# A change to a kernel

A Trainium2 kernel in raw Bass. Each change is traced through the code before it is run; then its result is given, and at the end why.

## The inputs

From the reference program:

~~~python
D_MODEL = 2048
BATCH = 1
SEQ = 512
DEPTH = 1
CHUNK = 64
Q_BLOCK = 128
N_MIXERS = 3
N_HEADS = 4
HEAD_DIM = 256
ATTN_WIDTH = N_HEADS * HEAD_DIM
DIFF_QK_DIM = HEAD_DIM // 2
D_FF = -(-8 * D_MODEL // (3 * 256)) * 256
RMS_EPS = 1e-6
DIFF_EPS = 1e-5
ALIBI_MAX_EXP = 8.0
HI = lax.Precision.HIGHEST
kernel_name = "chunk_causal_hybrid_fox_stickbreak_diffattn"
_drawn_inputs = setup_inputs
def setup_inputs(seed: int = 0) -> dict:
    key = jax.random.key(seed)
    keys = jax.random.split(key, 20)
    D, H, A = D_MODEL, N_HEADS, ATTN_WIDTH
    n_fox = len(range(0, DEPTH, N_MIXERS))
    n_sb = len(range(1, DEPTH, N_MIXERS))
    n_diff = len(range(2, DEPTH, N_MIXERS))
    def nrm(i, shape, scale):
        return jax.random.normal(keys[i], shape, jnp.float32) * scale
    return {
        "x": nrm(0, (BATCH, SEQ, D), 1.0),
        "norm_mix": 1.0 + nrm(1, (DEPTH, D), 0.02),
        "fox_w_in": nrm(2, (n_fox, D, 3 * A + H), D ** -0.5),
        "fox_b_f": 2.0 + nrm(3, (n_fox, H), 0.5),
        "fox_w_out": nrm(4, (n_fox, A, D), A ** -0.5),
        "sb_w_in": nrm(5, (n_sb, D, 3 * A), D ** -0.5),
        "sb_w_out": nrm(6, (n_sb, A, D), A ** -0.5),
        "diff_w_in": nrm(7, (n_diff, D, 3 * A), D ** -0.5),
        "diff_lambda_q1": nrm(8, (n_diff, DIFF_QK_DIM), 0.1),
        "diff_lambda_k1": nrm(9, (n_diff, DIFF_QK_DIM), 0.1),
        "diff_lambda_q2": nrm(10, (n_diff, DIFF_QK_DIM), 0.1),
        "diff_lambda_k2": nrm(11, (n_diff, DIFF_QK_DIM), 0.1),
        "diff_subln": 1.0 + nrm(12, (n_diff, HEAD_DIM), 0.02),
        "diff_w_out": nrm(13, (n_diff, A, D), A ** -0.5),
        "norm_ffn": 1.0 + nrm(14, (DEPTH, D), 0.02),
        "ffn_w_gate_up": nrm(15, (DEPTH, D, 2 * D_FF), D ** -0.5),
        "ffn_w_down": nrm(16, (DEPTH, D_FF, D), D_FF ** -0.5),
        "final_norm": 1.0 + nrm(17, (D,), 0.02),
    }
def setup_inputs(seed=0):
    import zlib
    import numpy as np
    out = dict(_drawn_inputs(seed))
    spreads = {}
    factors = {'norm_mix': 4.331, 'norm_ffn': 4.0, 'final_norm': 2.822}
    for name, (base, spread) in spreads.items():
        noise = np.random.default_rng([zlib.crc32(name.encode()), seed]).standard_normal(out[name].shape)
        drawn = base * np.exp(spread * noise) if base else spread * noise
        out[name] = __import__('jax').numpy.asarray(drawn.astype(out[name].dtype))
    for name, factor in factors.items():
        out[name] = (out[name] * factor).astype(out[name].dtype)
    return out
~~~

## The kernel

This version passes the check below. Parts that the changes do not touch are left out, as marked.

~~~python
from contextlib import ExitStack
import concourse.bass as bass
from concourse import mybir
F32 = mybir.dt.float32
F32R = mybir.dt.float32r
ALU = mybir.AluOpType
ACT = mybir.ActivationFunctionType
AX = mybir.AxisListType.X
P = 128
SLAB = 2048
RAW = 3
RING = 2
BANK = 512
RMS_EPS = 1e-6
FLT_MAX = 3.4028234e38
QK, VV = 4, 2
PER_HEAD = QK + VV
PASSES = ((0, 0), (0, 1), (1, 0))
class At:
    def __init__(self, off, per=0, i=0):
        assert per % (RAW * RING) == 0
        self.off, self.per, self.i = off, per, i
        self.raw, self.ring = off % RAW, off % RING
    def count(self, more=0):
        return self.per * self.i + (self.off + more)
    def landed(self):
        return (16 * (self.per // RAW)) * self.i + 16 * (self.off // RAW + 1)
    def plus(self, j):
        return At(self.off + j, self.per, self.i)
def fox_layer(nc, x, norm_mix, w_in, b_f, w_out, norm_ffn, w_gu, w_down, norm_out, out):
    _, S, D = x.shape
    H = b_f.shape[1]
    A = w_out.shape[1]
    HD = A // H
    F = w_down.shape[1]
    NT, ND = S // P, D // P
    NH = HD // P
    NK = A // P
    NC = D // BANK
    OWN = (3, 2)
    G = 4
    GROUPS = F // P // G
    FFN = 3 * G
    SCALE = HD ** -0.5
    FIRST_WO = PER_HEAD * H
    FIRST_FFN = FIRST_WO + 2 * NC
    SLABS = FIRST_FFN + FFN * GROUPS
    TRI = NT * (NT + 1) // 2 * P
    assert S == BANK and ND * P == SLAB and NC == NT == G == 4 and NH == 2 and GROUPS * G * P == F
    assert FIRST_FFN % RING == 0 and SCALE == 2.0 ** -4
    p_at = [tb * (tb + 1) // 2 * P for tb in range(NT)]
    pt_at = {0: (0, 0), 1: (1, 0), 3: (1, 3 * P), 2: (2, 0)}
    pt_cols = [BANK, BANK, 2 * P]
    PT_BANKS = len(pt_cols)
# ... lines 55 to 60 left out
    with ExitStack() as ctx:
        def sb(name, shape, dt=F32):
            return ctx.enter_context(nc.sbuf_tensor(name, shape, dt))
        def sem(name):
            return ctx.enter_context(nc.semaphore(name))
        def f32(ap):
            return ap.bitcast(F32)
        hT = [sb(f"hT_{n}", [P, ND, S], F32R) for n in ("hi", "lo")]
        split = [sb(f"split_{n}", [P, RING, SLAB], F32R) for n in ("hi", "lo")]
        raw = sb("raw", [P, RAW, SLAB])
        oT = [sb(f"oT_{n}", [P, NK, S], F32R) for n in ("hi", "lo")]
        tmp = sb("tmp", [P, 4, BANK])
        ident = sb("ident", [P, P])
        bound = sb("bound", [P, P])
        with nc.sbuf_tensor("xres", [P, NT, D], F32) as xres, nc.sbuf_tensor("gain", [P, D], F32) as gain:
            pass
        qk = [[sb(f"{w}T_{n}", [P, NH, S], F32R) for n in ("hi", "lo")] for w in "qk"]
        v = [sb(f"v_{n}", [P, NT, HD], F32R) for n in ("hi", "lo")]
        pT = [sb(f"pT_{n}", [P, TRI], F32R) for n in ("hi", "lo")]
        vT = sb("vT", [P, NH, S])
        decay_t = sb("decay_t", [P, S], F32R)
        decay_s = sb("decay_s", [P, S], F32R)
        decay_h = sb("decay_h", [P, S], F32R)
        rows = sb("rows", [P, H, 4])
        row_of = sb("row_of", [P, 8])
        head_of = sb("head_of", [P, H])
        wf = sb("wf", [P, ND, H])
        bf_all = sb("bf_all", [P, H])
        bf = sb("bf", [P, 1])
        half = sb("half", [P, 1])
        sumsq = sb("sumsq", [P, NT, NC])
        pairs = sb("pairs", [P, 2])
        var = sb("var", [P, NT])
        rstd = sb("rstd", [P, NT])
        negmax = sb("negmax", [P, NT])
        rowsum = sb("rowsum", [P, NT])
        rinv = sb("rinv", [P, NT])
        warm = f32(decay_s[:])
        ps = ctx.enter_context(nc.psum_tensor("ps", [P, 8, BANK], F32))
        PROJ = (0, 1)
        PVB = (2, 3)
        GATE = PVB[0]
        SC = (4, 5, 6, 7)
        YB = ((0, 1, 7, 4), (2, 3, 5, 6))
        GU = ((2, 3), (0, 1))
        x_in = [sem(f"x_in{i}") for i in range(NT)]
        gain_in = sem("gain_in")
        wf_in = sem("wf_in")
        bf_in = sem("bf_in")
        raw_in = [sem(f"raw_in{i}") for i in range(RAW)]
        out_done = sem("out_done")
        hi_ready = sem("hi_ready")
        lo_ready = sem("lo_ready")
        slab_used = sem("slab_used")
        const_set = sem("const_set")
        sq_done = sem("sq_done")
        stat = sem("stat")
        var_step = sem("var_step")
        rstd_ready = sem("rstd_ready")
        h_ready = sem("h_ready")
        scaled = sem("scaled")
        h_pool = sem("h_pool")
        weighted = sem("weighted")
        out_act = sem("out_act")
        out_dve = sem("out_dve")
        h_turned = sem("h_turned")
        hT_hi = sem("hT_hi")
        hT_done = sem("hT_done")
        pad_hi = sem("pad_hi")
        pad_lo = sem("pad_lo")
        warmed = sem("warmed")
        f_done = sem("f_done")
        gate_v = sem("gate_v")
        gate_s = sem("gate_s")
        qk_hi = sem("qk_hi")
        qk_done = sem("qk_done")
        v_taken = sem("v_taken")
        decay_ready = sem("decay_ready")
        s_done = sem("s_done")
        masked = sem("masked")
        max_ready = sem("max_ready")
        exp_done = sem("exp_done")
        inv_ready = sem("inv_ready")
        p_ready = sem("p_ready")
        vt_done = sem("vt_done")
        v_hi = sem("v_hi")
        v_ready = sem("v_ready")
        pt_done = sem("pt_done")
        pt_hi = sem("pt_hi")
        pt_ready = sem("pt_ready")
        pv_done = sem("pv_done")
        o_hi = sem("o_hi")
        o_ready = sem("o_ready")
        y_done = sem("y_done")
        added = sem("added")
        silu_done = sem("silu_done")
        a_done = sem("a_done")
        a_hi = sem("a_hi")
        a_ready = sem("a_ready")
        block = ctx.enter_context(nc.Block())
        def tmp_row(tb):
            return tmp[:, :, :].rearrange("p a b -> p (a b)")[:, p_at[tb]:p_at[tb] + (tb + 1) * P]
        def pad(part):
            return oT[0][:, part * 4:(part + 1) * 4, :].rearrange("p a b -> p (a b)").rearrange(
                "p (k n) -> p k n", n=P)
        def own_chunks(norm, tb, q):
            return NT * sum(OWN[:norm]) + OWN[norm] * tb + q + 1
        def shared_chunks(norm, tb, q):
            return NT * (norm * NC - sum(OWN[:norm])) + (NC - OWN[norm]) * tb + q - OWN[norm] + 1
        def wait_normalised(eng, norm, tb, q):
            if q < OWN[norm]:
                eng.wait_ge(h_ready, own_chunks(norm, tb, q))
            else:
                eng.wait_ge(h_pool, shared_chunks(norm, tb, q))
        DOWN = [(cb, tb) for cb in range(NC) for tb in range(NT)]
        LAST_DOWN = DOWN[:NT * (NC - 2)] + [(2, 0), (2, 1), (3, 0), (3, 1), (2, 2), (3, 2), (2, 3), (3, 3)]
        def nth(cb, tb, last=True):
            return (LAST_DOWN if last else DOWN).index((cb, tb)) + 1
        def down_bank(cb, tb, last):
            return (PROJ + PVB)[tb] if last and cb == NC - 1 else SC[tb]
        def finish_before(cb, tb, finish):
            at = LAST_DOWN.index((cb, tb))
            if at and LAST_DOWN[at - 1][0] == NC - 1:
                finish(LAST_DOWN[at - 1][1])
            if at == len(LAST_DOWN) - 1:
                finish(tb)
        def squared(cb, tb):
            return NT + NT * NC + nth(cb, tb)
        def weighed(cb, tb):
            return [at for at in LAST_DOWN if at[0] < NC - 1].index((cb, tb)) + 1
        def y(tb, cb):
            return xres[:, tb, cb * BANK:(cb + 1) * BANK]
        def turned(norm, tb, q):
            if norm == 0:
                return (PROJ + PVB if tb == 1 else SC)[q], (0, 0, 1, 3)[tb] * NC + q - NC + 1 if tb > 1 else 0
            return YB[0][q], NT * NC * norm + (tb - 1) * NC + q + 1 if tb else 0
        def wait_used(eng, at):
            n = at.off
            if n < FIRST_WO:
                eng.wait_ge(slab_used, at.per * at.i + (n + 1))
            elif n < FIRST_FFN:
                cb, second = divmod(n - FIRST_WO, 2)
                if second:
                    eng.wait_ge(y_done, NT * (cb + 1))
                else:
                    eng.wait_ge(slab_used, FIRST_WO + cb + 1)
            else:
                j = n - FIRST_FFN
                if j < 2 * G:
                    eng.wait_ge(slab_used, (2 * G) * at.i + (FIRST_WO + NC + j + 1))
                else:
                    eng.wait_ge(y_done, (NT * NC) * at.i + (NT * NC + NT * (j - 2 * G + 1)))
        def slab(parts, at, part, tile, cols):
            return parts[part][:, at.ring, tile * cols:(tile + 1) * cols]
        @block.sync
        def _(sp):
            def load(at, view, source, first=False):
                if not first:
                    sp.wait_ge(lo_ready, at.count(1 - RAW))
                sp.dma_start(view, source).then_inc(raw_in[at.raw], 16)
            def tile_of(at, cols):
                return raw[:, at.raw, :].rearrange("p (k n) -> p k n", n=cols)
            def load_head(h):
                at = At(0, PER_HEAD, h)
                for j in range(PER_HEAD):
                    a = at.plus(j)
                    col = h * HD + ((j // NH) * A + (j % NH) * P)
                    load(a, tile_of(a, P), w_in_v[:, :, bass.ds(col, P)],
                         first=isinstance(h, int) and j < RAW)
            for tb in range(NT):
                sp.dma_start(xres[:, tb, :], x_v[:, tb, :]).then_inc(x_in[tb], 16)
                if tb == 0:
                    sp.dma_start(gain[:], norm_mix.rearrange("a d -> (a d)").partition_broadcast(P)
                                 ).then_inc(gain_in, 16)
                if tb == 1:
                    with nc.allow_non_contiguous_dma(reason="the gate's four columns"):
                        sp.dma_start(wf[:], w_in_v[:, :, 3 * A:3 * A + H]).then_inc(wf_in, 16)
            sp.dma_start(bf_all[:], b_f.rearrange("a h -> (a h)").partition_broadcast(P)).then_inc(bf_in, 16)
            load_head(0)
            with sp.Fori(1, H) as h:
                load_head(h)
            for j in range(2 * NC):
                a = At(FIRST_WO + j)
                cb, kt = j // 2, (j % 2) * (NK // 2)
                load(a, tile_of(a, BANK), w_out_v[:, kt:kt + NK // 2, cb * BANK:(cb + 1) * BANK])
            with sp.Fori(0, GROUPS) as g:
                at = At(FIRST_FFN, FFN, g)
                for j in range(2 * G):
                    a = at.plus(j)
                    load(a, tile_of(a, P), w_gu_v[:, :, bass.ds(g * (G * P) + ((j // 2) * P + (j % 2) * F), P)])
                for cb in range(NC):
                    a = at.plus(2 * G + cb)
                    load(a, tile_of(a, BANK), w_down_v[:, bass.ds(g * G, G), cb * BANK:(cb + 1) * BANK])
            for tb in range(NT):
                for q, ready, count in ((1, out_act, 1), (3, out_dve, 1), (0, out_dve, 2), (2, out_act, 2)):
                    sp.wait_ge(ready, 2 * tb + count)
                    sp.dma_start(out_v[:, tb, q * BANK:(q + 1) * BANK], y(tb, q)).then_inc(out_done, 16)
            sp.wait_ge(out_done, 16 * NT * NC)
        @block.gpsimd
        def _(pool):
            nc.gpsimd.memset(warm, 0.0).then_inc(const_set, 1)
            nc.gpsimd.memset(half[:], -0.5).then_inc(const_set, 1)
            nc.gpsimd.memset(ident[:], 0.0).then_inc(const_set, 1)
            nc.gpsimd.memset(bound[:], FLT_MAX).then_inc(const_set, 1)
            nc.gpsimd.memset(rows[:], 0.0).then_inc(const_set, 1)
            pool.wait_ge(const_set, 5)
            nc.gpsimd.affine_select(out=ident[:], in_=ident[:], compare_op=ALU.not_equal, fill=1.0, base=0,
                                    pattern=[[-1, P]], channel_multiplier=1).then_inc(const_set, 1)
            for part in range(2):
                nc.gpsimd.memset(oT[0][:, part * 4:(part + 1) * 4, :].bitcast(F32), 0.0).then_inc(const_set, 1)
            nc.gpsimd.affine_select(out=bound[:], in_=bound[:], compare_op=ALU.is_ge, fill=-FLT_MAX, base=0,
                                    pattern=[[-1, P]], channel_multiplier=1).then_inc(const_set, 1)
            nc.gpsimd.affine_select(out=rows[:], in_=rows[:], compare_op=ALU.not_equal, fill=1.0, base=0,
                                    pattern=[[-32, H], [-1, 4]], channel_multiplier=1).then_inc(const_set, 1)
            steps = 0
            def step(ins):
                nonlocal steps
                steps += 1
                ins.then_inc(var_step, 1)
                pool.wait_ge(var_step, steps)
            for norm in range(2):
                for tb in range(NT):
                    v1 = var[:, tb:tb + 1]
                    if norm == 0:
                        pool.wait_ge(sq_done, tb + 1)
                        total = sumsq[:, tb, 0:1]
                    else:
                        pool.wait_ge(sq_done, NT + NT * NC * norm - NT + tb + 1)
                        step(nc.gpsimd.tensor_tensor(out=pairs[:], in0=sumsq[:, tb, 0:2], in1=sumsq[:, tb, 2:4],
                                                     op=ALU.add))
                        step(nc.gpsimd.tensor_tensor(out=v1, in0=pairs[:, 0:1], in1=pairs[:, 1:2], op=ALU.add))
                        total = v1
                    step(nc.gpsimd.tensor_scalar(v1, total, 1.0 / D, RMS_EPS, ALU.mult, ALU.add))
                    nc.gpsimd.tensor_tensor(out=rstd[:, tb:tb + 1], in0=v1, in1=half[:],
                                            op=ALU.pow).then_inc(rstd_ready, 1)
                    if tb == 0:
                        pool.wait_ge(gain_in, 16 * (norm + 1))
                    for q in range(OWN[norm], NC):
                        pool.wait_ge(scaled, shared_chunks(norm, tb, q))
                        nc.gpsimd.tensor_tensor(out=tmp[:, q, :], in0=tmp[:, q, :],
                                                in1=gain[:, q * BANK:(q + 1) * BANK],
                                                op=ALU.mult).then_inc(h_pool, 1)
            pool.wait_ge(gain_in, 16 * 3)
            for cb, tb in LAST_DOWN:
                v1 = var[:, tb:tb + 1]
                pool.wait_ge(sq_done, squared(cb, tb))
                if cb < NC - 1:
                    nc.gpsimd.tensor_tensor(out=y(tb, cb), in0=y(tb, cb), in1=gain[:, cb * BANK:(cb + 1) * BANK],
                                            op=ALU.mult).then_inc(weighted, 1)
                if cb == NC - 2:
                    step(nc.gpsimd.tensor_tensor(out=v1, in0=sumsq[:, tb, 0:1], in1=sumsq[:, tb, 1:2], op=ALU.add))
                    step(nc.gpsimd.tensor_tensor(out=v1, in0=v1, in1=sumsq[:, tb, 2:3], op=ALU.add))
                    step(nc.gpsimd.tensor_scalar(v1, v1, 1.0 / D, RMS_EPS, ALU.mult, ALU.add))
                if cb == NC - 1:
                    step(nc.gpsimd.tensor_scalar(v1, sumsq[:, tb, 3:4], 1.0 / D, v1, ALU.mult, ALU.add))
                    nc.gpsimd.tensor_tensor(out=rstd[:, tb:tb + 1], in0=v1, in1=half[:],
                                            op=ALU.pow).then_inc(rstd_ready, 1)
        CONSTS = 10
        @block.scalar
        def _(act):
            def split_hi(at, first=False):
                act.wait_ge(raw_in[at.raw], at.landed())
                if not first:
                    wait_used(act, at.plus(-RING))
                nc.scalar.activation(split[0][:, at.ring, :], raw[:, at.raw, :], ACT.Copy).then_inc(hi_ready, 1)
            def take_hT(norm, tb, chunks=range(NC)):
                for q in chunks:
                    act.wait_ge(h_turned, 4 * NT * norm + 4 * tb + q + 1)
                    nc.scalar.activation(hT[0][:, 4 * q:4 * q + 4, tb * P:(tb + 1) * P],
                                         ps[:, turned(norm, tb, q)[0], :].rearrange("p (c t) -> p c t", t=P),
                                         ACT.Copy).then_inc(hT_hi, 1)
            def scale(norm, tb):
                act.wait_ge(rstd_ready, NT * norm + tb + 1)
                for q in range(OWN[norm], NC):
                    if tb:
                        act.wait_ge(h_turned, 4 * NT * norm + 4 * tb + q - 3)
                    nc.scalar.activation(tmp[:, q, :], y(tb, q), ACT.Copy,
                                         scale=rstd[:, tb:tb + 1]).then_inc(scaled, 1)
            def softmax(h):
                for tb in range(NT):
                    act.wait_ge(max_ready, NT * h + (tb + 1))
                    nc.scalar.activation(tmp_row(tb), ps[:, SC[tb], 0:(tb + 1) * P], ACT.Exp,
                                         bias=negmax[:, tb:tb + 1],
                                         accum_out=rowsum[:, tb:tb + 1]).then_inc(exp_done, 1)
            def take_v(h):
                for b in range(2):
                    act.wait_ge(vt_done, 2 * h + (b + 1))
                    nc.scalar.activation(v[0][:, 2 * b:2 * b + 2, :],
                                         ps[:, PVB[b], :].rearrange("p (t d) -> p t d", d=HD),
                                         ACT.Copy).then_inc(v_hi, 1)
            def take_pT(h):
                for b in range(PT_BANKS):
                    act.wait_ge(pt_done, PT_BANKS * h + (b + 1))
                    nc.scalar.activation(pT[0][:, b * BANK:b * BANK + pt_cols[b]], ps[:, SC[b], 0:pt_cols[b]],
                                         ACT.Copy).then_inc(pt_hi, 1)
            def take_o(h):
                for d in range(NH):
                    act.wait_ge(pv_done, NH * h + (d + 1))
                    nc.scalar.activation(oT[0][:, h * NH + d, :], ps[:, PVB[d], :], ACT.Copy).then_inc(o_hi, 1)
            def take_qk(h, at, j):
                wait_used(act, at.plus(j))
                nc.scalar.activation(qk[j // NH][0][:, j % NH, :], ps[:, PROJ[j % 2], :], ACT.Copy,
                                     scale=SCALE if j < NH else 1.0).then_inc(qk_hi, 1)
            def head(at, h, before=None):
                fresh = before is None
# ... lines 366 to 387 left out
            def square_x(tb):
                act.wait_ge(x_in[tb], 16)
                if tb >= 2:
                    act.wait_ge(sq_done, tb - 1)
                nc.scalar.activation(oT[1][:, NC * (tb % 2):NC * (tb % 2) + NC, :],
                                     xres[:, tb, :].rearrange("p (c n) -> p c n", n=BANK),
                                     ACT.Square, accum_out=sumsq[:, tb, 0:1]).then_inc(sq_done, 1)
            square_x(0)
            scale(0, 0)
            take_hT(0, 0, range(0, NC // 2))
            square_x(1)
            take_hT(0, 0, range(NC // 2, NC))
            act.wait_ge(wf_in, 16)
            act.wait_ge(const_set, CONSTS)
            for r in range(4):
                nc.scalar.activation(pad(0)[:, :, r::32], wf[:], ACT.Copy).then_inc(pad_hi, 1)
            scale(0, 1)
            take_hT(0, 1)
            square_x(2)
            square_x(3)
            scale(0, 2)
            split_hi(At(0), first=True)
            take_hT(0, 2)
            scale(0, 3)
            take_hT(0, 3)
            split_hi(At(1), first=True)
            act.wait_ge(gate_v, 1)
            nc.scalar.activation(tmp[:, 1, :], tmp[:, 0, :], ACT.Abs).then_inc(gate_s, 1)
            act.wait_ge(gate_s, 1)
            nc.scalar.activation(tmp[:, 2, :], tmp[:, 1, :], ACT.Exp, scale=-1.0).then_inc(gate_s, 1)
            act.wait_ge(gate_s, 2)
            nc.scalar.activation(tmp[:, 3, :], tmp[:, 2, :], ACT.Ln, bias=1.0).then_inc(gate_s, 1)
            head(At(0, PER_HEAD, 0), 0)
            with act.Fori(1, H) as h:
                head(At(0, PER_HEAD, h), h, before=h - 1)
            wo = At(FIRST_WO)
            split_hi(wo.plus(1))
            softmax(H - 1)
            take_v(H - 1)
            take_pT(H - 1)
            take_o(H - 1)
            act.wait_ge(pv_done, NH * H)
            act.wait_ge(pt_ready, PT_BANKS * H)
            for cb in range(NC):
                act.dma_start(xres[:, :, cb * BANK:(cb + 1) * BANK],
                              x_v[:, :, cb * BANK:(cb + 1) * BANK]).then_inc(x_in[cb], 16)
            act.dma_start(gain[:], norm_ffn.rearrange("a d -> (a d)").partition_broadcast(P)).then_inc(gain_in, 16)
            def square(count, cb, tb, scratch):
                act.wait_ge(added, count)
                nc.scalar.activation(scratch, y(tb, cb),
                                     ACT.Square, accum_out=sumsq[:, tb, cb:cb + 1]).then_inc(sq_done, 1)
            split_hi(wo.plus(2))
            for cb in range(NC - 1):
                for tb in range(NT):
                    square(NT * cb + tb + 1, cb, tb, ps[:, YB[cb % 2][tb], :])
                split_hi(wo.plus(2 * cb + 3))
                if cb < NC - 2:
                    split_hi(wo.plus(2 * cb + 4))
            last = NC - 1
            for tb in range(NT):
                if tb == NT - 1:
                    split_hi(wo.plus(2 * NC))
                square(NT * last + tb + 1, last, tb, ps[:, YB[last % 2][tb], :])
                if tb == NT - 1:
                    split_hi(wo.plus(2 * NC + 1))
                    scale(1, tb)
                if tb:
                    take_hT(1, tb - 1)
                if tb < NT - 1:
                    scale(1, tb)
            take_hT(1, NT - 1)
            wait_normalised(act, 1, NT - 1, OWN[1] - 1)
            wait_normalised(act, 1, NT - 1, NC - 1)
            act.dma_start(gain[:], norm_out.partition_broadcast(P)).then_inc(gain_in, 16)
            def finish(tb):
                act.wait_ge(rstd_ready, NT * 2 + tb + 1)
                for cb in (1, 2):
                    act.wait_ge(weighted, weighed(cb, tb))
                    nc.scalar.activation(y(tb, cb), y(tb, cb), ACT.Copy,
                                         scale=rstd[:, tb:tb + 1]).then_inc(out_act, 1)
            def ffn(g, last=False):
                at = At(FIRST_FFN, FFN, g)
                for f in range(G):
                    wait_used(act, at.plus(2 * f))
                    nc.scalar.activation(tmp[:, f % 2, :], ps[:, GU[f % 2][0], :], ACT.Silu).then_inc(silu_done, 1)
                    split_hi(at.plus(2 * f + 2))
                    act.wait_ge(a_done, G * g + (f + 1))
                    nc.scalar.activation(oT[0][:, f, :], tmp[:, 2 + f % 2, :], ACT.Copy).then_inc(a_hi, 1)
                    split_hi(at.plus(2 * f + 3))
                if not last:
                    for cb in range(NC):
                        split_hi(at.plus(2 * G + 2 + cb))
                    return
                for cb, tb in LAST_DOWN:
                    if cb < NC - 2 and tb == 0:
                        split_hi(at.plus(2 * G + 2 + cb))
                    if cb:
                        act.wait_ge(sq_done, squared(cb - 1, tb))
                    square(NT * NC * GROUPS + nth(cb, tb), cb, tb, tmp[:, tb, :])
                    finish_before(cb, tb, finish)
            with act.Fori(0, GROUPS - 1) as g:
                ffn(g)
            ffn(GROUPS - 1, last=True)
        @block.vector
        def _(dve):
            def split_lo(at):
                dve.wait_ge(hi_ready, at.count(1))
                nc.vector.tensor_tensor(split[1][:, at.ring, :], raw[:, at.raw, :],
                                        f32(split[0][:, at.ring, :]), ALU.subtract).then_inc(lo_ready, 1)
            def take_hT(norm, tb):
                for q in range(4):
                    n = 4 * NT * norm + 4 * tb + q
                    dve.wait_ge(hT_hi, n + 1)
                    nc.vector.tensor_tensor(hT[1][:, 4 * q:4 * q + 4, tb * P:(tb + 1) * P],
                                            ps[:, turned(norm, tb, q)[0], :].rearrange("p (c t) -> p c t", t=P),
                                            f32(hT[0][:, 4 * q:4 * q + 4, tb * P:(tb + 1) * P]),
                                            ALU.subtract).then_inc(hT_done, 1)
            def normalise(norm, tb):
                dve.wait_ge(rstd_ready, NT * norm + tb + 1)
                if tb == 0:
                    dve.wait_ge(gain_in, 16 * (norm + 1))
                for q in range(OWN[norm]):
                    if tb:
                        dve.wait_ge(h_turned, 4 * NT * norm + 4 * tb + q - 3)
                    nc.vector.scalar_tensor_tensor(tmp[:, q, :], y(tb, q),
                                                   rstd[:, tb:tb + 1], gain[:, q * BANK:(q + 1) * BANK],
                                                   ALU.mult, ALU.mult).then_inc(h_ready, 1)
            def softmax(h):
                for tb in range(NT):
                    dve.wait_ge(s_done, NT * h + (tb + 1))
                    diag = ps[:, SC[tb], tb * P:(tb + 1) * P]
                    nc.vector.tensor_tensor(diag, diag, bound[:], ALU.min).then_inc(masked, 1)
                    dve.wait_ge(masked, NT * h + (tb + 1))
                    nc.vector.reduce_max(negmax[:, tb:tb + 1], ps[:, SC[tb], 0:(tb + 1) * P], AX,
                                         negate=True).then_inc(max_ready, 1)
                for tb in range(NT):
                    dve.wait_ge(exp_done, NT * h + (tb + 1))
                    nc.vector.reciprocal(rinv[:, tb:tb + 1], rowsum[:, tb:tb + 1]).then_inc(inv_ready, 1)
                    dve.wait_ge(inv_ready, NT * h + (tb + 1))
                    nc.vector.tensor_scalar(tmp_row(tb), tmp_row(tb), rinv[:, tb:tb + 1], None,
                                            ALU.mult).then_inc(p_ready, 1)
            def take_v(h):
                for b in range(2):
                    dve.wait_ge(v_hi, 2 * h + (b + 1))
                    nc.vector.tensor_tensor(v[1][:, 2 * b:2 * b + 2, :],
                                            ps[:, PVB[b], :].rearrange("p (t d) -> p t d", d=HD),
                                            f32(v[0][:, 2 * b:2 * b + 2, :]), ALU.subtract).then_inc(v_ready, 1)
            def take_pT(h):
                for b in range(PT_BANKS):
                    at = slice(b * BANK, b * BANK + pt_cols[b])
                    dve.wait_ge(pt_hi, PT_BANKS * h + (b + 1))
                    nc.vector.tensor_tensor(pT[1][:, at], ps[:, SC[b], 0:pt_cols[b]], f32(pT[0][:, at]),
                                            ALU.subtract).then_inc(pt_ready, 1)
            def take_o(h):
                for d in range(NH):
                    dve.wait_ge(o_hi, NH * h + (d + 1))
                    nc.vector.tensor_tensor(oT[1][:, h * NH + d, :], ps[:, PVB[d], :],
                                            f32(oT[0][:, h * NH + d, :]), ALU.subtract).then_inc(o_ready, 1)
            def take_qk(h, j):
                dve.wait_ge(qk_hi, QK * h + (j + 1))
                hi, lo = (part[:, j % NH, :] for part in qk[j // NH])
                nc.vector.scalar_tensor_tensor(lo, ps[:, PROJ[j % 2], :], SCALE if j < NH else 1.0, f32(hi),
                                               ALU.mult, ALU.subtract).then_inc(qk_done, 1)
            def head(at, h, head_col, before=None):
# ... lines 552 to 617 left out
                                           ALU.add).then_inc(gate_v, 1)
            nc.vector.scalar_tensor_tensor(decay_s[:], logs, row_of[:, 7:8], z, ALU.mult,
                                           ALU.add).then_inc(gate_v, 1)
            dve.wait_ge(gate_v, 10)
            head(At(0, PER_HEAD, 0), 0, head_of[:, 0:1])
            with dve.Fori(1, H) as h:
                head(At(0, PER_HEAD, h), h, head_of[:, bass.ds(h, 1)], before=h - 1)
            wo = At(FIRST_WO)
            split_lo(wo.plus(1))
            softmax(H - 1)
            take_v(H - 1)
            take_pT(H - 1)
            take_o(H - 1)
            def add(count, cb, bank, tb):
                dve.wait_ge(y_done, count)
                part = y(tb, cb)
                nc.vector.tensor_tensor(part, ps[:, bank, :], part, ALU.add).then_inc(added, 1)
            split_lo(wo.plus(2))
            for cb in range(NC - 1):
                dve.wait_ge(x_in[cb], 32)
                for tb in range(NT):
                    add(NT * cb + tb + 1, cb, YB[cb % 2][tb], tb)
                split_lo(wo.plus(2 * cb + 3))
                if cb < NC - 2:
                    split_lo(wo.plus(2 * cb + 4))
            cb = NC - 1
            dve.wait_ge(x_in[cb], 32)
            for tb in range(NT):
                if tb == NT - 1:
                    split_lo(wo.plus(2 * NC))
                add(NT * cb + tb + 1, cb, YB[cb % 2][tb], tb)
                if tb == NT - 1:
                    normalise(1, tb)
                    split_lo(wo.plus(2 * NC + 1))
                if tb:
                    take_hT(1, tb - 1)
                if tb < NT - 1:
                    normalise(1, tb)
            take_hT(1, NT - 1)
            def finish(tb):
                dve.wait_ge(rstd_ready, NT * 2 + tb + 1)
                dve.wait_ge(gain_in, 16 * 3)
                nc.vector.scalar_tensor_tensor(y(tb, NC - 1), y(tb, NC - 1), rstd[:, tb:tb + 1],
                                               gain[:, (NC - 1) * BANK:NC * BANK],
                                               ALU.mult, ALU.mult).then_inc(out_dve, 1)
                dve.wait_ge(weighted, tb + 1)
                nc.vector.tensor_scalar(y(tb, 0), y(tb, 0), rstd[:, tb:tb + 1], None,
                                        ALU.mult).then_inc(out_dve, 1)
            def ffn(g, last=False):
                at = At(FIRST_FFN, FFN, g)
                for f in range(G):
                    split_lo(at.plus(2 * f + 2))
                    dve.wait_ge(silu_done, G * g + (f + 1))
                    wait_used(dve, at.plus(2 * f + 1))
                    a = tmp[:, 2 + f % 2, :]
                    nc.vector.tensor_tensor(a, ps[:, GU[f % 2][1], :], tmp[:, f % 2, :],
                                            ALU.mult).then_inc(a_done, 1)
                    dve.wait_ge(a_hi, G * g + (f + 1))
                    nc.vector.tensor_tensor(oT[1][:, f, :], a, f32(oT[0][:, f, :]),
                                            ALU.subtract).then_inc(a_ready, 1)
                    split_lo(at.plus(2 * f + 3))
                for cb, tb in LAST_DOWN if last else DOWN:
                    add((NT * NC) * g + (NT * NC + nth(cb, tb, last)), cb, down_bank(cb, tb, last), tb)
                    if last:
                        finish_before(cb, tb, finish)
                    if tb == NT - 1 and not (last and cb >= NC - 2):
                        split_lo(at.plus(2 * G + 2 + cb))
            with dve.Fori(0, GROUPS - 1) as g:
                ffn(g)
            ffn(GROUPS - 1, last=True)
        @block.tensor
        def _(pe):
            def products(bank, stationary, moving, tiles, first=True, last=True):
                for t in tiles:
                    for sp, mp in PASSES:
                        ins = nc.tensor.matmul(bank, stationary(sp, t), moving(mp, t),
                                               start=first and t == tiles[0] and (sp, mp) == PASSES[0],
                                               stop=last and t == tiles[-1] and (sp, mp) == PASSES[-1])
                return ins
            def turn(norm, tb):
                for q in range(4):
                    bank, used = turned(norm, tb, q)
                    wait_normalised(pe, norm, tb, q)
                    if used:
                        pe.wait_ge(hT_done, used)
                    for c in range(4):
                        ins = nc.tensor.transpose(ps[:, bank, c * P:(c + 1) * P],
                                                  tmp[:, q, c * P:(c + 1) * P], ident[:])
                    ins.then_inc(h_turned, 1)
            ALL = slice(0, S)
            EARLY, LATE = slice(0, S // 2), slice(S // 2, S)
            def project(at, bank, tokens=ALL, tiles=range(ND)):
                pe.wait_ge(lo_ready, at.count(1))
                return products(ps[:, bank, tokens], lambda part, k: slab(split, at, part, k, P),
                                lambda part, k: hT[part][:, k, tokens], tiles, first=tiles[0] == 0,
                                last=tiles[-1] == ND - 1)
            def scores(h):
                pe.wait_ge(decay_ready, h + 1)
                pe.wait_ge(qk_done, QK * h + QK)
                for tb in range(NT):
                    t, keys = slice(tb * P, (tb + 1) * P), (tb + 1) * P
                    bank = ps[:, SC[tb], 0:keys]
                    products(bank, lambda part, d: qk[0][part][:, d, t], lambda part, d: qk[1][part][:, d, 0:keys],
                             range(NH), last=False)
                    nc.tensor.matmul(bank, decay_t[:, t], decay_h[:, 0:keys], start=False,
                                     stop=True).then_inc(s_done, 1)
            def turn_v(h):
                pe.wait_ge(v_taken, VV * h + VV)
                for b in range(2):
                    for tb in (2 * b, 2 * b + 1):
                        for d in range(NH):
                            col = (tb % 2) * HD + d * P
                            ins = nc.tensor.transpose(ps[:, PVB[b], col:col + P], vT[:, d, tb * P:(tb + 1) * P],
                                                      ident[:])
                    ins.then_inc(vt_done, 1)
            def turn_p(h):
                pe.wait_ge(p_ready, NT * h + NT)
                for b in range(PT_BANKS):
                    for s in (s for s in pt_at if pt_at[s][0] == b):
                        for tb in range(s, NT):
                            col = pt_at[s][1] + (tb - s) * P
                            ins = nc.tensor.transpose(ps[:, SC[b], col:col + P],
                                                      tmp_row(tb)[:, s * P:(s + 1) * P], ident[:])
                    ins.then_inc(pt_done, 1)
            def weigh_v(h):
                pe.wait_ge(v_ready, 2 * h + 2)
                for n, s in enumerate(pt_at):
                    b, col = pt_at[s]
                    pe.wait_ge(pt_ready, PT_BANKS * h + (b + 1))
                    for d in range(NH):
                        ins = products(ps[:, PVB[d], s * P:S], lambda part, k: v[part][:, k, d * P:(d + 1) * P],
                                       lambda part, k: pT[part][:, b * BANK + col:b * BANK + col + S - k * P],
                                       [s], first=n == 0, last=n == NT - 1)
                        if n == NT - 1:
                            ins.then_inc(pv_done, 1)
# ... lines 753 to 768 left out
            def stay_warm(n):
                for _ in range(n):
                    ins = nc.tensor.matmul(ps[:, PROJ[0], :], warm[:, 0:P], warm, start=True, stop=True)
                ins.then_inc(warmed, 1)
            padded = [pad(0), pad(1)]
            def gate(tokens, tiles):
                return products(ps[:, GATE, tokens], lambda part, k: padded[part][:, k, :],
                                lambda part, k: hT[part][:, k, tokens], tiles, first=tiles[0] == 0,
                                last=tiles[-1] == ND - 1)
# ... lines 778 to 801 left out
            def mix(cb, tb, tiles, first=False, last=False):
                at = wo.plus(2 * cb)
                return products(ps[:, YB[cb % 2][tb], :], lambda part, k: oT[part][:, k, tb * P:(tb + 1) * P],
                                lambda part, k: slab(split, at.plus(k // 4), part, k % 4, BANK),
                                tiles, first=first, last=last)
# ... lines 807 to 824 left out
            def half(cb, part, tb):
                pe.wait_ge(lo_ready, wo.plus(2 * cb + part).count(1))
                if part == 0 and cb >= 2:
                    pe.wait_ge(sq_done, NT + NT * (cb - 2) + tb + 1)
                ins = mix(cb, tb, range(4 * part, 4 * part + 4), first=part == 0, last=part == 1)
                if part == 1:
                    ins.then_inc(y_done, 1)
                elif tb == NT - 1:
                    ins.then_inc(slab_used, 1)
# ... lines 834 to 837 left out
            for tb, part in ((0, 0), (1, 0), (0, 1), (1, 1), (2, 0), (2, 1), (3, 0), (3, 1)):
                if part == 1 and tb == 2:
                    turn(1, 0)
                half(NC - 1, part, tb)
                if part == 1 and tb == 2:
                    turn(1, 1)
            turn(1, 2)
            def ffn(g, first=False, last=False):
                at = At(FIRST_FFN, FFN, g)
                if first:
# ... lines 848 to 854 left out
                    project(at.plus(1), 3, LATE).then_inc(slab_used, 1)
                for f in range(1 if first else 0, G):
                    if f >= 2:
                        pe.wait_ge(a_ready, G * g + (f - 1))
                    for up in range(2):
                        project(at.plus(2 * f + up), GU[f % 2][up]).then_inc(slab_used, 1)
                def down(cb, tb, tiles, start=True, stop=True):
                    a = at.plus(2 * G + cb)
                    return products(ps[:, down_bank(cb, tb, last), :], lambda part, k: oT[part][:, k, tb * P:(tb + 1) * P],
                                    lambda part, k: slab(split, a, part, k, BANK), tiles, first=start, last=stop)
                def bank_free(cb, tb):
                    before = NT * NC + nth(cb - 1, tb, last) if cb else nth(NC - 1, tb, last=False)
                    pe.wait_ge(added, (NT * NC) * g + before)
                pe.wait_ge(a_ready, G * g + (G - 1))
# ... lines 869 to 873 left out
                for tb in range(2):
                    down(0, tb, [G - 1], start=False).then_inc(y_done, 1)
                for cb, tb in (LAST_DOWN if last else DOWN)[2:]:
                    pe.wait_ge(lo_ready, at.plus(2 * G + cb).count(1))
                    if not (last and cb == NC - 1):
                        bank_free(cb, tb)
                    down(cb, tb, range(G)).then_inc(y_done, 1)
# ... lines 881 to 884 left out
_INS = ["x", "norm_mix", "fox_w_in", "fox_b_f", "fox_w_out", "norm_ffn", "ffn_w_gate_up", "ffn_w_down", "final_norm"]
def kernel(**inputs):
# ... lines 887 to 892 left out
    for name in _INS:
        a = _np.ascontiguousarray(inputs[name])
        arrays[f"in_{name}_dram"] = a
        args.append(nc.dram_tensor(f"in_{name}_dram", a.shape, _mybir.dt.from_np(a.dtype), kind="ExternalInput").ap())
    shape = tuple(inputs["x"].shape)
    args.append(nc.dram_tensor("out_0_dram", shape, _mybir.dt.float32, kind="ExternalOutput").ap())
    fox_layer(nc, *args)
    r = _run(nc, [arrays], core_ids=[0])
    return r.results[0]["out_0_dram"]
~~~

## The check

Each version is built for the chip and then run in the instruction-level simulator with its race detector on. The run must end, and the outputs must be finite and agree with the reference within bounds. A version can fail by a data race, a semaphore race, a deadlock, NaN or inf, wrong values, a read of memory that it has not written, or a refusal by the build. The simulator fills memory that was never written with NaN and refuses most reads of bytes that still belong to an earlier tile. The race detector takes semaphore waits and drains, with what follows from them, as order. Queue order serves between TensorE's matmuls and transposes, except in the row-tile case below; on another engine it does not order a compute instruction's write after an earlier compute instruction's read, whatever the distance. It also counts as data races, when nothing orders them, two engines on one PSUM bank and 32-partition quadrant, reads included; two matmuls from different row tiles of one tiling mode into one bank and quadrant; and two Pool instructions in which different Q7 cores both read or both write the same 16 partitions, the cores being counted from each operand's start partition. A wait on an engine's compute instruction covers its earlier compute instructions. Most reads of SBUF or PSUM bytes last written under another tensor's name are refused, padding included.

## Change 1, to the kernel above

~~~diff
--- before.py
+++ after.py
@@ -167,6 +167,8 @@
             return NT * sum(OWN[:norm]) + OWN[norm] * tb + q + 1
         def shared_chunks(norm, tb, q):
             return NT * (norm * NC - sum(OWN[:norm])) + (NC - OWN[norm]) * tb + q - OWN[norm] + 1
+        def gains(norm, q):
+            return 16 * (norm + 2) if norm or q >= NC // 2 else 16
         def wait_normalised(eng, norm, tb, q):
             if q < OWN[norm]:
                 eng.wait_ge(h_ready, own_chunks(norm, tb, q))
@@ -229,8 +231,9 @@
                          first=isinstance(h, int) and j < RAW)
             for tb in range(NT):
                 sp.dma_start(xres[:, tb, :], x_v[:, tb, :]).then_inc(x_in[tb], 16)
-                if tb == 0:
-                    sp.dma_start(gain[:], norm_mix.rearrange("a d -> (a d)").partition_broadcast(P)
+                if tb < 2:
+                    cols = slice(tb * (D // 2), (tb + 1) * (D // 2))
+                    sp.dma_start(gain[:, cols], norm_mix[:, cols].rearrange("a d -> (a d)").partition_broadcast(P)
                                  ).then_inc(gain_in, 16)
                 if tb == 1:
                     with nc.allow_non_contiguous_dma(reason="the gate's four columns"):
@@ -294,13 +297,13 @@
                     nc.gpsimd.tensor_tensor(out=rstd[:, tb:tb + 1], in0=v1, in1=half[:],
                                             op=ALU.pow).then_inc(rstd_ready, 1)
                     if tb == 0:
-                        pool.wait_ge(gain_in, 16 * (norm + 1))
+                        pool.wait_ge(gain_in, gains(norm, NC - 1))
                     for q in range(OWN[norm], NC):
                         pool.wait_ge(scaled, shared_chunks(norm, tb, q))
                         nc.gpsimd.tensor_tensor(out=tmp[:, q, :], in0=tmp[:, q, :],
                                                 in1=gain[:, q * BANK:(q + 1) * BANK],
                                                 op=ALU.mult).then_inc(h_pool, 1)
-            pool.wait_ge(gain_in, 16 * 3)
+            pool.wait_ge(gain_in, gains(2, NC - 1))
             for cb, tb in LAST_DOWN:
                 v1 = var[:, tb:tb + 1]
                 pool.wait_ge(sq_done, squared(cb, tb))
@@ -504,9 +507,9 @@
                                             ALU.subtract).then_inc(hT_done, 1)
             def normalise(norm, tb):
                 dve.wait_ge(rstd_ready, NT * norm + tb + 1)
-                if tb == 0:
-                    dve.wait_ge(gain_in, 16 * (norm + 1))
                 for q in range(OWN[norm]):
+                    if tb == 0:
+                        dve.wait_ge(gain_in, gains(norm, q))
                     if tb:
                         dve.wait_ge(h_turned, 4 * NT * norm + 4 * tb + q - 3)
                     nc.vector.scalar_tensor_tensor(tmp[:, q, :], y(tb, q),
@@ -656,7 +659,7 @@
             take_hT(1, NT - 1)
             def finish(tb):
                 dve.wait_ge(rstd_ready, NT * 2 + tb + 1)
-                dve.wait_ge(gain_in, 16 * 3)
+                dve.wait_ge(gain_in, gains(2, NC - 1))
                 nc.vector.scalar_tensor_tensor(y(tb, NC - 1), y(tb, NC - 1), rstd[:, tb:tb + 1],
                                                gain[:, (NC - 1) * BANK:NC * BANK],
                                                ALU.mult, ALU.mult).then_inc(out_dve, 1)
~~~

### Trace

1. Hunks in the diff's order.
 - New helper `gains(norm, q)`: gives counts for semaphore `gain_in`; touches no memory.
 - `block.sync`: one `dma_start` into `gain[:]` becomes two, for `tb` 0 and 1, into `gain[:, 0:1024]` and `gain[:, 1024:2048]`, each adding 16 to `gain_in`.
 - `block.gpsimd`, norm loop: at `tb == 0` the wait is now `gains(norm, NC - 1)`.
 - `block.gpsimd`, before `LAST_DOWN`: the wait is now `gains(2, NC - 1)`.
 - `block.vector`, `normalise`: the wait moves into the `q` loop, at `tb == 0`, with `gains(norm, q)`.
 - `block.vector`, `finish`: `16 * 3` becomes `gains(2, NC - 1)`.

2. Values of the helper, from `16 * (norm + 2) if norm or q >= NC // 2 else 16` with NC = 4. For norm 0: q = 0 and 1 give 16, q = 2 and 3 give 32. Norm 1 gives 48 for every q. Norm 2 gives 64. The increments are the two halves of `norm_mix` (16 + 16), then `norm_ffn` (16, from `act.dma_start(gain[:], norm_ffn...`), then `norm_out` (16). The full totals are 16, 32, 48 and 64. No wait asks for more than is delivered, so the counts starve nobody.

3. The new DMA operands. D // 2 = 1024, so `cols` is 0:1024 for `tb` = 0 and 1024:2048 for `tb` = 1. Source `norm_mix[:, cols]` has shape [1, 1024]; `rearrange("a d -> (a d)")` joins a size-1 dimension with a unit-step one, which describes 1024 contiguous elements at offset 0 or 1024, broadcast over 128 partitions. Destination `gain[:, cols]` is [128, 1024], 4 KiB per partition, and the partitions stay in dim 0. Together the two cover all 2048 columns, with no gap and no overlap. Shape and element counts agree on both sides.

4. Issue order on `sp`: x for tb 0; gain half 0; x for tb 1; gain half 1; `wf`; x for tb 2; x for tb 3; `bf_all`. No `wait_ge` stands between gain half 0 and gain half 1. The second is therefore issued without anything known about the first one's completion, and both can be in flight together. Both carry `.then_inc(gain_in, 16)`.

5. Pool in norm 0: OWN[0] = 3, so `range(OWN[norm], NC)` is q = 3 alone. It reads `gain[:, 1536:2048]`, in half 1. Its wait at `tb == 0` is 32, the sum of everything issued on `gain_in` up to then. Reaching 32 needs both DMAs in full, because the only further increments come from the ACT queue much later. For `tb` 1, 2 and 3 Pool relies on the same earlier wait in its own stream. This reader is covered.

6. DVE in norm 0, `normalise(0, 0)`, trip by trip. q = 0 waits for 16, then reads `gain[:, 0:512]`. q = 1 waits for 16, then reads `gain[:, 512:1024]`. q = 2 waits for 32, then reads `gain[:, 1024:1536]`. The third is covered as in step 5. Question: does 16 at q = 0 show that half 0 has landed?

7. The candidate increments for that 16 are the ones of step 4. The Trainium skill, in its DMA page, states that a DMA runs on up to 16 engines that finish independently, each adding its own +1, and that when two DMAs in flight share one semaphore, a wait for the first one's count can pass on the second one's early completions. With the HWDGE queue of SP, any engines not used are even credited at once. With 128 partitions, k = 16 on both halves: for instance 14 engines of half 0 plus 2 of half 1 give 16, while the remaining engines' partitions of half 0 are still stale. The page also says that completion is not FIFO per issuing engine, so placing both DMAs on `sp` does not repair the count.

8. Could something else order the two before the DVE's q = 0? The lines before it in `normalise` are `dve.wait_ge(rstd_ready, NT * norm + tb + 1)`, which is 1. That comes from Pool's `pow` after `sq_done` 1, which comes from `square_x(0)` after `x_in[0]` reaches 16. This chain concerns x for tb 0 only. Pool's own gain wait comes after that `pow` and does not precede `rstd_ready` 1. So nothing in the chain covers either half of gain, and nothing keeps half 1's issue after the DVE's wait. The left-out DVE lines of `head` and around it might hold an earlier wait in the setup, but the added call itself asks for 16 and no printed line supplies a stronger one. The suspicion stands: the value 16 can be met by increments of either DMA.

9. The before-state for contrast: one DMA on `gain_in` was issued at the start, so 16 could only mean that DMA. The neighbouring loads use separate semaphores, `x_in[tb]` and `raw_in[at.raw]`. Reuse of a `raw_in` slot is gated by `lo_ready`, and `out_done` is waited on only for its grand total.

10. Norm 1: `gains(1, q)` = 48. The `norm_ffn` DMA is issued by ACT after `pv_done` and `pt_ready` waits, all downstream of `h_ready`/`h_pool` of norm 0 through the projections, and so downstream of the 32 waits. It is the sole DMA then in flight on `gain_in`. DVE at `tb == 0` repeats the 48 wait for q = 0, 1 and 2-limited by OWN[1] = 2, so only q = 0 and 1; Pool takes q = 2 and 3 with 48. Fine.

11. Norm 2: the `norm_out` DMA follows `wait_normalised(act, 1, NT - 1, ...)` for both the DVE and the Pool share, so the earlier readers of `gain` have finished and 48 was reached. Pool and `finish` wait for 64. Fine.

12. Memory: no tensor is added; `gain` keeps its place and its name. The removed pre-loop DVE wait is replaced before each q at `tb` 0, so later rows inherit 32 from q = 2. A deadlock has no source here.

13. Weighing. The one fault is the 16 wait at q = 0 and 1 of `normalise(0, 0)`: two unordered DMA increments of 16 on one semaphore, with an intermediate threshold. A consequence is that the gain read is not truly ordered after its write, so a data race report is the second possibility; but what breaks first is the meaning of the wait. It follows from program structure, on every schedule, even if the values happen to be right. The forecast is a semaphore race on `gain_in`.

Verdict before the run: it fails with a semaphore race (chance of passing: 10 in 100).

### Result

The version failed with a semaphore race.

~~~text
SemaphoreRace: DVE (I-1019) waits for semaphore $104 gain_in >= 16, which can be met by SP (I-53) (incremented it to 16) and also by SP (I-55) (incremented it to 32): on hardware the wait may pass after either.
~~~

## Trying a fix

Steps 6 to 8 found this fault. I-1019 is the DVE wait of 16 at q = 0 (or q = 1) in `normalise`; I-53 and I-55 are the two gain halves on `gain_in`. The repair tried gives each half its own semaphore, which keeps both loads in flight.

~~~diff
--- before.py
+++ after.py
@@ -106,4 +106,5 @@
         x_in = [sem(f"x_in{i}") for i in range(NT)]
         gain_in = sem("gain_in")
+        gain_late = sem("gain_late")
         wf_in = sem("wf_in")
         bf_in = sem("bf_in")
@@ -168,6 +169,9 @@
         def shared_chunks(norm, tb, q):
             return NT * (norm * NC - sum(OWN[:norm])) + (NC - OWN[norm]) * tb + q - OWN[norm] + 1
-        def gains(norm, q):
-            return 16 * (norm + 2) if norm or q >= NC // 2 else 16
+        def wait_gain(eng, norm, q):
+            if norm == 0 and q >= NC // 2:
+                eng.wait_ge(gain_late, 16)
+            else:
+                eng.wait_ge(gain_in, 16 * (norm + 1))
         def wait_normalised(eng, norm, tb, q):
             if q < OWN[norm]:
@@ -235,5 +239,5 @@
                     cols = slice(tb * (D // 2), (tb + 1) * (D // 2))
                     sp.dma_start(gain[:, cols], norm_mix[:, cols].rearrange("a d -> (a d)").partition_broadcast(P)
-                                 ).then_inc(gain_in, 16)
+                                 ).then_inc(gain_late if tb else gain_in, 16)
                 if tb == 1:
                     with nc.allow_non_contiguous_dma(reason="the gate's four columns"):
@@ -298,5 +302,5 @@
                                             op=ALU.pow).then_inc(rstd_ready, 1)
                     if tb == 0:
-                        pool.wait_ge(gain_in, gains(norm, NC - 1))
+                        wait_gain(pool, norm, NC - 1)
                     for q in range(OWN[norm], NC):
                         pool.wait_ge(scaled, shared_chunks(norm, tb, q))
@@ -304,5 +308,5 @@
                                                 in1=gain[:, q * BANK:(q + 1) * BANK],
                                                 op=ALU.mult).then_inc(h_pool, 1)
-            pool.wait_ge(gain_in, gains(2, NC - 1))
+            wait_gain(pool, 2, NC - 1)
             for cb, tb in LAST_DOWN:
                 v1 = var[:, tb:tb + 1]
@@ -510,5 +514,5 @@
                 for q in range(OWN[norm]):
                     if tb == 0:
-                        dve.wait_ge(gain_in, gains(norm, q))
+                        wait_gain(dve, norm, q)
                     if tb:
                         dve.wait_ge(h_turned, 4 * NT * norm + 4 * tb + q - 3)
@@ -660,5 +664,5 @@
             def finish(tb):
                 dve.wait_ge(rstd_ready, NT * 2 + tb + 1)
-                dve.wait_ge(gain_in, gains(2, NC - 1))
+                wait_gain(dve, 2, NC - 1)
                 nc.vector.scalar_tensor_tensor(y(tb, NC - 1), y(tb, NC - 1), rstd[:, tb:tb + 1],
                                                gain[:, (NC - 1) * BANK:NC * BANK],
~~~

Only half 0 can now bring `gain_in` to 16; later loads make it 32 and 48, matching `16 * (norm + 1)`. `gain_late` has one producer. Pool no longer waits for half 0 in norm 0, but reads only half 1, and `norm_ffn` is issued downstream of the DVE's waits on both halves. The new risks are one more semaphore and a left-out use of `gain_in`; both look small. Chance of passing: 93 in 100.

The patched version passed the check.

The run confirms that a semaphore per half removes the race; it was a simulator run, and the patched version was not run on a chip. The fault is cured, not hidden: both halves stay in flight, and `wait_gain` lets the DVE start `q = 0` on half 0 alone. Pool drops its norm 0 wait on half 0, whose columns it does not read then. The change is kept whole, and no printed line needs the same repair.

## Why change 1 failed

The deciding rule is the checker's, and the message reports its breach at the wait for 16. An increment that a wait for at least a count did not count is safe when it is ordered after the wait, or after the increments that the wait counted. The second half's increment is ordered after neither. The Trainium skill, in its DMA page, gives the ground in hardware, as step 7 tells.

Before the change, one `norm_mix` copy stood on `gain_in`, so 16 could only mean that copy.

By that page the result could be wrong on a chip: the DVE might multiply by stale columns of `gain[:, 0:1024]` (not run).

The trace in hindsight. Steps 4, 7 and 8 hold and decide the case: the two issues have no wait between them, the count does not tell the halves apart, and `rstd_ready` orders only x. The recounted values 16, 16, 32 and 32 for norm 0, then 48 and 64, agree with `gains`.

Step 8 left one doubt, an earlier DVE wait in left-out lines; the message settles that none ordered the two increments to the checker's satisfaction. The patched version passed with only the semaphores and their waits changed, which agrees with steps 3 and 12: the split of the copy itself brings no fault that the check finds.

To carry over. When one load is split into several copies on one semaphore, check every wait below the full total: unless the next copy is issued only after that wait is met, or after a wait that shows the copies it counts to have landed, give each copy its own semaphore.
